# A change to a kernel

A Trainium2 kernel in Tile. Each change is traced through the code before it is run; then its result is given, and at the end why.

## The reference

~~~python
import jax, jax.numpy as jnp
from jax import lax
import numpy as np
D_MODEL = 1024
BATCH = 1
SEQ = 128
DEPTH = 2
DEC_BATCH = 1
DEC_SEQ = 512
PAST_LEN = 128
GRID_W = 64
N_MIXERS = 2
N_FOURIER_LAYERS = (DEPTH + 1) // 2
N_NA_LAYERS = DEPTH // 2
N_HEADS = 16
HEAD_DIM = D_MODEL // N_HEADS
N_FOURIER_GROUPS = 8
FOURIER_GROUP_DIM = D_MODEL // N_FOURIER_GROUPS
WIN_ROWS_MAX = 8
WIN_COLS = 16
D_FF = 2816
N_MOD = 9
RMS_EPS = 1e-6
kernel_name = "hybrid_fnet_natten_macaron_step"
def _rmsnorm(x, g):
    x32 = x.astype(jnp.float32)
    y = x32 * lax.rsqrt(jnp.mean(x32 * x32, axis=-1, keepdims=True) + RMS_EPS)
    return (y * g.astype(jnp.float32)).astype(x.dtype)
def _modulation(cond, w_mod, b_mod):
    m = jax.nn.silu(cond) @ w_mod + b_mod
    return m.reshape(cond.shape[0], N_MOD, D_MODEL)
def _modulated_prenorm(x, g, m, k):
    return _rmsnorm(x, g) * (1 + m[:, 3 * k + 1, None]) + m[:, 3 * k, None]
def _swiglu(h, w1, w2):
    gate, up = jnp.split(h @ w1, 2, axis=-1)
    return (jax.nn.silu(gate) * up) @ w2
def _half_ffn(x, m, k, g_pre, g_post, w1, w2):
    h = _modulated_prenorm(x, g_pre, m, k)
    return x + 0.5 * m[:, 3 * k + 2, None] * _rmsnorm(_swiglu(h, w1, w2), g_post)
def _fourier_mix(h, w_in, w_out):
    b, s, _ = h.shape
    u = (h @ w_in).reshape(b, s, N_FOURIER_GROUPS, FOURIER_GROUP_DIM)
    f = jnp.fft.fft2(u.astype(jnp.float32), axes=(1, 3), norm="ortho").real
    return f.astype(h.dtype).reshape(b, s, D_MODEL) @ w_out
def _split_heads(t):
    b, s, _ = t.shape
    return t.reshape(b, s, N_HEADS, HEAD_DIM).transpose(0, 2, 1, 3)
def _merge_heads(t):
    b, h, s, dh = t.shape
    return t.transpose(0, 2, 1, 3).reshape(b, s, h * dh)
def _qkv(h, w_qkv):
    q, k, v = jnp.split(h @ w_qkv, 3, axis=-1)
    return _split_heads(q) * (HEAD_DIM ** -0.5), _split_heads(k), _split_heads(v)
def _context_attention(q, k, v):
    s = jnp.einsum('bhqd,bhkd->bhqk', q, k).astype(jnp.float32)
    p = jax.nn.softmax(s, axis=-1).astype(v.dtype)
    return jnp.einsum('bhqk,bhkd->bhqd', p, v)
def _neighbourhood_attention(q, k, v, k_ctx, v_ctx, rpb, rows):
    b, h, s, dh = q.shape
    kh = min(WIN_ROWS_MAX, rows)
    qg = q.reshape(b, h, rows, GRID_W, dh)
    kg = k.reshape(b, h, rows, GRID_W, dh)
    vg = v.reshape(b, h, rows, GRID_W, dh)
    cols = jnp.arange(GRID_W)
    col_start = jnp.clip(cols - WIN_COLS // 2, 0, GRID_W - WIN_COLS)
    col_idx = col_start[:, None] + jnp.arange(WIN_COLS)[None, :]
    col_off = col_idx - cols[:, None] + (WIN_COLS - 1)
    n_loc = kh * WIN_COLS
    def row_block(r):
        rs = jnp.clip(r - kh // 2, 0, rows - kh)
        q_r = lax.dynamic_index_in_dim(qg, r, axis=2, keepdims=False)
        k_rows = lax.dynamic_slice_in_dim(kg, rs, kh, axis=2)
        v_rows = lax.dynamic_slice_in_dim(vg, rs, kh, axis=2)
        k_win = jnp.take(k_rows, col_idx, axis=3)
        v_win = jnp.take(v_rows, col_idx, axis=3)
        bias_rows = lax.dynamic_slice_in_dim(rpb, rs - r + (WIN_ROWS_MAX - 1), kh, axis=1)
        bias = jnp.take(bias_rows, col_off, axis=2).transpose(0, 2, 1, 3)
        s_loc = jnp.einsum('bhwd,bhiwjd->bhwij', q_r, k_win).astype(jnp.float32) + bias[None].astype(jnp.float32)
        s_ctx = jnp.einsum('bhwd,bhpd->bhwp', q_r, k_ctx).astype(jnp.float32)
        logits = jnp.concatenate([s_loc.reshape(b, h, GRID_W, n_loc), s_ctx], axis=-1)
        p = jax.nn.softmax(logits, axis=-1).astype(v.dtype)
        p_loc = p[..., :n_loc].reshape(b, h, GRID_W, kh, WIN_COLS)
        p_ctx = p[..., n_loc:]
        return (jnp.einsum('bhwij,bhiwjd->bhwd', p_loc, v_win)
                + jnp.einsum('bhwp,bhpd->bhwd', p_ctx, v_ctx))
    o = lax.map(row_block, jnp.arange(rows))
    return o.transpose(1, 0, 3, 2, 4).reshape(b, s, h * dh)
def setup_inputs(seed: int = 0) -> dict:
    key = jax.random.key(seed)
    ks = jax.random.split(key, 18)
    f32 = jnp.float32
    def nrm(k, shape, scale):
        return jax.random.normal(k, shape, f32) * scale
    return {
        "x_prompt": nrm(ks[0], (BATCH, SEQ, D_MODEL), 1.0),
        "x_sample": nrm(ks[1], (DEC_BATCH, DEC_SEQ, D_MODEL), 1.0),
        "cache_k": nrm(ks[2], (DEC_BATCH, N_NA_LAYERS, N_HEADS, PAST_LEN, HEAD_DIM), 1.0),
        "cache_v": nrm(ks[3], (DEC_BATCH, N_NA_LAYERS, N_HEADS, PAST_LEN, HEAD_DIM), 1.0),
        "c": nrm(ks[4], (DEC_BATCH, D_MODEL), 1.0),
        "c_ctx": nrm(ks[5], (D_MODEL,), 1.0),
        "w_mod": nrm(ks[6], (DEPTH, D_MODEL, N_MOD * D_MODEL), 0.5 * D_MODEL ** -0.5),
        "b_mod": nrm(ks[7], (DEPTH, N_MOD * D_MODEL), 0.01),
        "norm_pre": 1.0 + nrm(ks[8], (DEPTH, 3, D_MODEL), 0.02),
        "norm_post": 1.0 + nrm(ks[9], (DEPTH, 3, D_MODEL), 0.02),
        "ffn_w1": nrm(ks[10], (DEPTH, 2, D_MODEL, 2 * D_FF), D_MODEL ** -0.5),
        "ffn_w2": nrm(ks[11], (DEPTH, 2, D_FF, D_MODEL), D_FF ** -0.5),
        "four_w_in": nrm(ks[12], (N_FOURIER_LAYERS, D_MODEL, D_MODEL), D_MODEL ** -0.5),
        "four_w_out": nrm(ks[13], (N_FOURIER_LAYERS, D_MODEL, D_MODEL), D_MODEL ** -0.5),
        "na_w_qkv": nrm(ks[14], (N_NA_LAYERS, D_MODEL, 3 * D_MODEL), D_MODEL ** -0.5),
        "na_w_out": nrm(ks[15], (N_NA_LAYERS, D_MODEL, D_MODEL), D_MODEL ** -0.5),
        "na_rpb": nrm(ks[16], (N_NA_LAYERS, N_HEADS, 2 * WIN_ROWS_MAX - 1, 2 * WIN_COLS - 1), 0.02),
    }
def reference(x_prompt, x_sample, cache_k, cache_v, c, c_ctx, w_mod, b_mod, norm_pre, norm_post,
              ffn_w1, ffn_w2, four_w_in, four_w_out, na_w_qkv, na_w_out, na_rpb):
    rows = x_sample.shape[1] // GRID_W
    xp = x_prompt
    xs = x_sample
    new_k = []
    new_v = []
    for i in range(DEPTH):
        m_ctx = _modulation(c_ctx[None, :], w_mod[i], b_mod[i])
        m_lat = _modulation(c, w_mod[i], b_mod[i])
        xp = _half_ffn(xp, m_ctx, 0, norm_pre[i, 0], norm_post[i, 0], ffn_w1[i, 0], ffn_w2[i, 0])
        xs = _half_ffn(xs, m_lat, 0, norm_pre[i, 0], norm_post[i, 0], ffn_w1[i, 0], ffn_w2[i, 0])
        hp = _modulated_prenorm(xp, norm_pre[i, 1], m_ctx, 1)
        hs = _modulated_prenorm(xs, norm_pre[i, 1], m_lat, 1)
        j = i // N_MIXERS
        if i % N_MIXERS == 0:
            yp = _fourier_mix(hp, four_w_in[j], four_w_out[j])
            ys = _fourier_mix(hs, four_w_in[j], four_w_out[j])
        else:
            qp, kp, vp = _qkv(hp, na_w_qkv[j])
            new_k.append(kp)
            new_v.append(vp)
            yp = _merge_heads(_context_attention(qp, kp, vp)) @ na_w_out[j]
            qs, ks_, vs = _qkv(hs, na_w_qkv[j])
            ys = _neighbourhood_attention(qs, ks_, vs, cache_k[:, j], cache_v[:, j], na_rpb[j], rows) @ na_w_out[j]
        xp = xp + m_ctx[:, 5, None] * _rmsnorm(yp, norm_post[i, 1])
        xs = xs + m_lat[:, 5, None] * _rmsnorm(ys, norm_post[i, 1])
        xp = _half_ffn(xp, m_ctx, 2, norm_pre[i, 2], norm_post[i, 2], ffn_w1[i, 1], ffn_w2[i, 1])
        xs = _half_ffn(xs, m_lat, 2, norm_pre[i, 2], norm_post[i, 2], ffn_w1[i, 1], ffn_w2[i, 1])
    new_cache_k = jnp.stack(new_k, axis=1)
    new_cache_v = jnp.stack(new_v, axis=1)
    return (xp, xs, new_cache_k, new_cache_v)
_drawn_inputs = setup_inputs
def setup_inputs(seed=0):
    import zlib
    import numpy as np
    out = dict(_drawn_inputs(seed))
    spreads = {}
    factors = {'b_mod': 2.987, 'norm_post': 5.421, 'na_rpb': 8.0}
    for name, (base, spread) in spreads.items():
        noise = np.random.default_rng([zlib.crc32(name.encode()), seed]).standard_normal(out[name].shape)
        drawn = base * np.exp(spread * noise) if base else spread * noise
        out[name] = __import__('jax').numpy.asarray(drawn.astype(out[name].dtype))
    for name, factor in factors.items():
        out[name] = (out[name] * factor).astype(out[name].dtype)
    return out
~~~

## The kernel

This version passes the check below. Parts that the changes do not touch are left out, as marked.

~~~python
from contextlib import ExitStack
from functools import partial
import numpy as np
import concourse.bacc as bacc
import concourse.bass as bass
import concourse.tile as tile
from concourse import mybir
from concourse.bass_utils import run_bass_kernel_spmd
from concourse.masks import make_identity
F32 = mybir.dt.float32
F32R = mybir.dt.float32r
AF = mybir.ActivationFunctionType
ALU = mybir.AluOpType
PSUM = bass.MemoryType.PSUM
P = 128
D = 1024
NCH = D // P
LAT = 512
CTX = 128
TOK = LAT + CTX
HALF = TOK // 2
DEPTH = 2
DFF = 2816
NF = DFF // P
HEADS = 16
HD = 64
QUADS = 4
GRID_W = 64
ROWS = 8
WIN = 16
GROUP = 128
EPS = 1e-6
MASKED = -1e30
UNIT = 1024
NWU = 6
NRAW = 4
NBLK = 20
PE_MOD = 4
PE_AT = (0, 2, 3, 5)
SLICES = ((0, 4), (4, 8), (8, 12), (12, 16), (16, 22))
FAST = range(4, NF - 2)
BEHIND = (28, 20, 28, 28, 24, 0)
BANKS = {"main": 4, "score": 2, "turn": 1, "sum": 1}
TEMPS = {"square": (2, TOK), "total": (2, TOK), "rms": (2, 3 * P), "left": (4, 384), "right": (3, 384)}
SEGS = (
# ... lines 46 to 48 left out
SPAN = ((0, HALF), (HALF, TOK))
BOTH = ((0, 0), (1, 0), (0, 1), (1, 1))
BM = 896
KL = 640
QUERY_SEGS = (((0, HALF, 64),), ((HALF, 448, HALF + 64), (448, LAT, 0)))
KEY_SEGS = (((0, P, P), (P, HALF, 3 * P)), ((HALF, 384, HALF + 256), (384, LAT, 0)))
BLOCK_KEYS = (slice(0, 3), slice(3, 0, -1), slice(2, 5), slice(0, 5, 2))
BLOCK_BIAS = (slice(0, 5, 2), slice(3, 6), slice(4, 7), slice(3, 6))
TAKEN = (
    ((0, 448, 64, ((0, 3), (2, None))), (64, 0, 64, ((1, 0), (2, None)))),
    ((0, 64, P, ((0, 1), (1, None), (2, 0))),),
    ((0, 192, P, ((0, None), (1, 1), (2, 2))),),
    ((0, 320, P, ((0, 3), (1, None), (2, 2))),),
)
QKV_ORDER = [("q", 0), ("k", 0), ("q", 1), ("k", 1), ("v0", 1), ("v1", 1), ("v0", 0), ("v1", 0), ("v0", 1), ("v1", 1)]
for _c in range(2, NCH):
    QKV_ORDER += [("q", _c), ("k", _c)]
    if _c % 2 == 0 and _c > 2:
        QKV_ORDER += [("v0", _c // 2), ("v1", _c // 2)]
QKV = list(dict.fromkeys(QKV_ORDER))
def queries(pair, p0):
    return pair[0][:, p0 * LAT : (p0 + 1) * LAT]
class Hidden:
    def __init__(self, block, quads):
        self.new, self.quads, self.blocks = block, quads, {}
    def block(self, part, c, half):
        key = (part, c // 4, half) if self.quads else (part, c // 2)
        if key not in self.blocks:
            self.blocks[key] = self.new(F32R).rearrange("p (c t) -> p c t", c=4 if self.quads else 2)
        return self.blocks[key]
    def at(self, part, c, half, n=1):
        b = self.block(part, c, half)
        if self.quads:
            return b[:, c % 4 : c % 4 + n, :]
        lo, hi = SPAN[half]
        return b[:, c % 2 : c % 2 + n, lo:hi]
    def chunk(self, c, half):
        return self.at(0, c, half)[:, 0, :], self.at(1, c, half)[:, 0, :]
    def tokens(self, part, c, a, b):
        return self.block(part, c, 0)[:, c % 2, a:b]
class Kernel:
    def __init__(self, ctx, tc, io, subs=6):
        self.tc, self.nc, self.io, self.subs = tc, tc.nc, io, subs
        pool = lambda name, bufs, **k: ctx.enter_context(tc.tile_pool(name=name, bufs=bufs, **k))
# ... lines 93 to 106 left out
        self.now = 0.0
        self.side = [None, None]
        self.normed = [[True, True], [True, True]]
        self.woven = []
        self.latest = None
        self.xs = {}
        self.hs = {n: Hidden(self.ring, n % 3 != 1) for n in range(DEPTH * 3)}
        self.fast = {}
    def name(self, what):
        self.serial += 1
        return f"{what}_{self.serial}"
    def bank(self, kind="main"):
        return self.psum.tile([P, 512], F32, tag=kind, name=self.name(kind), bufs=BANKS[kind])
    def temp(self, kind):
        n, width = TEMPS[kind]
        return self.tmp.tile([P, width], F32, tag=kind, name=self.name(kind), bufs=n)
    def ring(self, dt):
        return self.blkp.tile([P, 2 * TOK], dt, tag="blk", name=self.name("ring"))
    def col(self, n):
        return self.small.tile([P, n], F32, tag=f"col{n}", name=self.name("col"))
    def raw_tile(self, src, width=UNIT):
        t = self.raw.tile([P, UNIT], F32, tag="raw", name=self.name("raw"))[:, :width]
        self.nc.sync.dma_start(out=t, in_=src)
        return t
    def unit(self, i, ahead=3):
        while self.sent <= min(i + ahead, len(self.units) - 1):
            self.split_done[self.sent] = self.send(*self.units[self.sent])
            self.sent += 1
        return self.split_done[i]
    def send(self, kind, src):
        nc, two, one = self.nc, slice(512, UNIT), slice(0, 512)
        at = slice(0, UNIT)
        if kind in ("plain", "block", "gate"):
            raw = self.raw_tile(src)
            self.fast["gate"] = raw
        elif kind == "sums":
            up, gate = self.raw_tile(src), self.fast["gate"]
            raw = self.raw.tile([P, UNIT], F32, tag="raw", name=self.name("sums"))
            nc.vector.tensor_tensor(raw[:, one], gate[:, one], up[:, one], op=ALU.add)
            nc.vector.tensor_tensor(up[:, one], up[:, one], up[:, two], op=ALU.add)
            nc.vector.tensor_tensor(raw[:, two], gate[:, one], up[:, one], op=ALU.add)
            self.fast["up"], self.fast["sums"] = up, raw
        elif kind == "up":
# ... lines 150 to 157 left out
        else:
            hi, lo = (self.wts.tile([P, UNIT], F32R, tag=tag, name=self.name(tag))[:, :n] for tag in ("hi", "lo"))
# ... lines 160 to 162 left out
        return hi, lo
    def behind(self, n=1):
        for _ in range(n):
            if self.background:
                self.background.pop(0)()
    def split(self, hi, lo, src):
        self.nc.scalar.activation(hi, src, AF.Copy)
        return self.nc.vector.tensor_tensor(lo, src, hi.bitcast(F32), op=ALU.subtract)
    def mm3(self, out, whi, wlo, xhi, xlo, start, stop, more=False):
        mm = partial(self.nc.tensor.matmul, skip_group_check=True) if more else self.nc.tensor.matmul
        mm(out, whi, xhi, start=start, stop=False)
        mm(out, whi, xlo, start=False, stop=False)
        self.latest = mm(out, wlo, xhi, start=False, stop=stop)
        self.tick(3 * 0.46 * max(256, out.free_size()))
    def tick(self, ns):
        self.now += ns
        for half in (0, 1):
            while self.side[half] and self.side[half][0] <= self.now:
                self.step(half)
        while self.woven and self.due <= self.now:
            self.due += self.pace
            self.woven.pop(0)()
    def step(self, half):
        due, gen = self.side[half]
        wait = next(gen, None)
        self.side[half] = None if wait is None else (max(due, 0) + wait, gen)
    def launch(self, half, gen, wait):
        assert self.side[half] is None
        self.normed[half] = [False, False]
        self.side[half] = (self.now + wait, gen)
    def finish(self, half):
        while self.side[half]:
            self.step(half)
    def proj(self, w, at, half, ktiles=NCH, kind="main"):
        ps = self.bank(kind)
        for k in range(ktiles):
            a = at(k)
            self.mm3(ps[:, :HALF], w[0][:, a : a + P], w[1][:, a : a + P], *self.h.chunk(k, half), k == 0, k == ktiles - 1)
        return ps
    def multi(self, ws, half):
        pss = [self.bank() for _ in ws]
        for k in range(NCH):
            a = k * P
            for w, ps in zip(ws, pss):
                self.mm3(ps[:, :HALF], w[0][:, a : a + P], w[1][:, a : a + P], *self.h.chunk(k, half),
                         k == 0, k == NCH - 1)
        return pss
    def setup(self):
        nc, io, keep = self.nc, self.io, self.keep
        self.y = keep.tile([P, NCH, TOK], F32, name="y")
        self.wide = keep.tile([P, 2, D], F32, name="wide")
        self.vec = keep.tile([P, DEPTH * 120], F32, name="vec")
        self.sk = keep.tile([P, NCH, 2], F32, name="sk")
        self.mod = keep.tile([P, DEPTH, 2, 72], F32, name="mod")
        self.coef = keep.tile([P, DEPTH, 3, 3, 2, NCH], F32, name="coef")
        self.ones = keep.tile([P, P], F32, name="ones")
        self.ident = keep.tile([P, P], F32, name="ident")
        self.eps = keep.tile([P, 1], F32, name="eps")
        self.junk = keep.tile([P, D], mybir.dt.bfloat16, name="junk")
# ... lines 222 to 237 left out
    def begin(self):
        nc, io = self.nc, self.io
# ... lines 240 to 249 left out
        ps = self.bank("turn")
        for n, (kind, j) in enumerate(order):
            if kind == "k" or len(late) >= 8:
                raw = self.ring(F32)[:, :UNIT]
            else:
                raw = self.wts.tile([P, UNIT], F32, tag=("hi", "lo")[len(late) % 2], name=self.name("first"))
# ... lines 256 to 282 left out
    def new_x(self, n):
        self.xs[n] = [self.ring(F32).rearrange("p (c t) -> p c t", c=2) for _ in range(NCH // 2)]
    def xpair(self, n, c, half):
        lo, hi = SPAN[half]
        return self.xs[n][c // 2][:, :, lo:hi]
    def bias_of(self, layer, idx):
        a = layer * 120 + idx * NCH
        return self.vec[:, a : a + NCH]
    def gain_of(self, layer, sub, post):
        a = layer * 120 + 72 + (24 if post else 0) + sub * NCH
        return self.vec[:, a : a + NCH]
    def gemv(self, raw, layer, j, conds=(0, 1)):
        for cond in conds:
            last = self.nc.vector.scalar_tensor_tensor(
                out=self.junk, in0=raw, scalar=1.0, in1=self.wide[:, cond, :],
                op0=ALU.mult, op1=ALU.mult, accum_out=self.mod[:, layer, cond, j : j + 1])
        return last
    def coefs(self, layer, idx, conds=(0, 1)):
        nc = self.nc
        sub, what = divmod(idx, 3)
        for cond in conds:
# ... lines 304 to 312 left out
            else:
                nc.vector.scalar_tensor_tensor(out=c, in0=m, scalar=1.0 if sub == 1 else 0.5,
                                               in1=self.gain_of(layer, sub, True), op0=ALU.mult, op1=ALU.mult)
    def pair(self, tile, c, half, n=2):
        lo, hi = SPAN[half]
        return tile[:, c : c + n, lo:hi]
    def sum_square(self, acc, src):
        nc = self.nc
        if acc is None:
            acc = self.temp("total").rearrange("p (c t) -> p c t", c=2)
            nc.scalar.activation(acc, src, AF.Square)
            return acc
        sq = self.temp("square").rearrange("p (c t) -> p c t", c=2)
        nc.scalar.activation(sq, src, AF.Square)
        nc.vector.tensor_tensor(acc, acc, sq, op=ALU.add)
        return acc
# ... lines 329 to 346 left out
    def inverse_rms(self, acc):
# ... lines 348 to 357 left out
        ps = self.bank("sum")
# ... lines 359 to 362 left out
        col = self.col(3)
# ... lines 364 to 366 left out
        ps = self.bank("sum")
# ... lines 368 to 376 left out
        return r
    def pre(self, layer, sub, half, acc=None):
        nc = self.nc
        first = acc is None
# ... lines 381 to 386 left out
        self.normed[half][1] = True
# ... lines 388 to 424 left out
        self.normed[half][0] = True
        return acc
    def ffn(self, layer, which, base, boundary):
# ... lines 428 to 431 left out
        quad = lambda t: t.rearrange("p (c t) -> p c t", c=4)
        def hidden(f, v, half):
            lo, hi = SPAN[half]
            self.split(g[f][:, 0, lo:hi], g[f][:, 1, lo:hi], v[:, :HALF])
# ... lines 436 to 461 left out
        def late(f, j, half):
# ... lines 463 to 476 left out
            return ps
        def part(i, k):
            return sums[i][0][:, k, :], sums[i][1][:, k, :]
        def combine(step):
            if step == 0:
                if n:
                    self.spilled = [self.dram.tile([P, 2 * TOK], F32, tag=f"spill{c}", name=self.name("spill"))
# ... lines 484 to 501 left out
        def w1_fast(f):
            g[f] = self.ring(F32R).rearrange("p (a t) -> p a t", a=2)
            u = base + self.w1_at[f]
            def product(ps, unit, at, x, start):
                w = self.unit(u + unit)
                for k in range(4):
                    a = at + k * P
                    self.mm3(ps[:, :HALF], w[0][:, a : a + P], w[1][:, a : a + P], *x(k), start and k == 0, k == 3, not start)
# ... lines 510 to 543 left out
        def seed(s, half, m):
            lo, hi = SPAN[half]
            ps = seeded[s, half, m] = self.bank()
            with self.tc.high_priority():
                nc.scalar.activation(ps[:, :HALF], self.y[:, m, lo:hi], AF.Copy)
# ... lines 549 to 563 left out
        for op, a, half in self.ffn_plan:
# ... lines 565 to 591 left out
        plan = []
        for half in (0, 1):
# ... lines 594 to 606 left out
        for half in (0, 1):
# ... lines 608 to 613 left out
        for op, v, half in plan:
# ... lines 615 to 626 left out
    def w2_tile(self, s, m, i):
        t = m * (SLICES[s][1] - SLICES[s][0]) + i
        return self.w2_at[s] + t // 8, t % 8 * P
    def list_units(self):
        io = self.io
        self.plan_ffn()
        self.bases = []
        for i in range(DEPTH):
            for sub in range(3):
                self.bases.append(len(self.units))
                if sub != 1:
                    for op, v, j in self.ffn_units:
                        if op == "w2":
                            self.units.append(("plain", io["w2"][i, sub // 2, v + j]))
                        elif op == "w1":
                            self.units.append(("block" if v in (3, NF - 1) else "plain", io["w1"][i, sub // 2, v, j]))
                        else:
                            self.units.append((op, None if v is None else io["w1"][i, sub // 2, v, j]))
                    continue
                if i == 0:
                    self.square_units("four_in")
                    self.units += [("plain", io["dft"][m]) for m in range(2)]
                    self.square_units("four_out")
                else:
                    self.units += [("plain", io["qkv"][QKV.index(key)]) for key in QKV_ORDER]
                    self.square_units("na_out")
    def square_units(self, name):
        self.units += [("block" if m >= NWU else "plain", self.io[name][m]) for m in range(NCH)]
    def out_proj(self, layer, base, boundary, rest=None):
        nc = self.nc
        acc = [None, None]
        order = [(m, h) for h in (0, 1) for m in range(NCH)]
        early = {}
        if rest:
            for k in range(NCH):
                if k == NCH - 1:
                    rest()
                for m, half in order[:4]:
                    if k == 0:
                        early[m, half] = self.bank()
                    w, a = self.unit(base + m), k * P
                    self.mm3(early[m, half][:, :HALF], w[0][:, a : a + P], w[1][:, a : a + P],
                             *self.h.chunk(k, half), k == 0, k == NCH - 1)
        for m, half in order:
            lo, hi = SPAN[half]
            ps = early.get((m, half)) or self.proj(self.unit(base + m), lambda k: k * P, half)
            y = self.y[:, m, lo:hi]
            nc.scalar.activation(y, ps[:, :HALF], AF.Copy)
            acc[half] = self.weigh(layer, 1, half, m, acc[half])
            if layer == 0 and half == 0 and m < 6:
                self.behind()
            if m == NCH - 1:
                boundary(half, acc[half])
    def fourier(self, base, boundary):
        nc = self.nc
        small = self.ring(F32)
# ... lines 683 to 713 left out
        for half in (0, 1):
# ... lines 715 to 744 left out
        def positions(g):
# ... lines 746 to 762 left out
            nc.vector.scalar_tensor_tensor(out=h.tokens(1, g, LAT, TOK), in0=pa[:, 384:512], scalar=fc,
                                           in1=h.tokens(0, g, LAT, TOK).bitcast(F32), op0=ALU.add, op1=ALU.subtract)
            self.split(h.tokens(0, g, 0, LAT), h.tokens(1, g, 0, LAT), y[:, :LAT])
        channels(0)
        for g in range(NCH):
# ... lines 768 to 770 left out
            if g < 6:
                self.behind()
        self.out_proj(0, base + NCH + 2, boundary)
    def weave(self, parts, ns):
        assert not self.woven
        self.woven = parts
        self.pace = ns / max(1, len(parts))
        self.due = self.now + self.pace
    def flush(self):
        while self.woven:
            self.woven.pop(0)()
    def attention(self, base, boundary):
        nc, io = self.nc, self.io
        self.cache = [self.ring(F32)[:, :D] for _ in range(2)]
        for i in range(2):
            nc.sync.dma_start(out=self.cache[i], in_=io["cache"][:, i])
        at = {key: base + n for n, key in enumerate(QKV_ORDER)}
        early = {key: base + QKV_ORDER.index(key) for key in QKV_ORDER}
        pairs, values, ctx_qk = {}, {}, {}
        def open_pair(c):
            pairs[c] = tuple(self.ring(F32R) for _ in range(3))
        sides = [(slice(64 * p0, 64 * p0 + 64), slice(64 - 64 * p0, 128 - 64 * p0)) for p0 in range(2)]
        def query(c, half, ps):
            qs = [queries(pairs[c], p0) for p0 in range(2)]
            base = SPAN[half][0]
            for lo, hi, to in QUERY_SEGS[half]:
                for p0, (rows, other) in enumerate(sides):
                    nc.scalar.activation(qs[p0][rows, to : to + hi - lo], ps[rows, lo - base : hi - base], AF.Copy,
                                         scale=HD ** -0.5)
            if half:
                ctx_qk[c] = self.temp("rms")
                for p0, (rows, other) in enumerate(sides):
                    q = ctx_qk[c][:, p0 * P : (p0 + 1) * P]
                    nc.gpsimd.memset(q[other], 0.0)
                    nc.scalar.activation(q[rows], ps[rows, LAT - HALF : HALF], AF.Copy, scale=HD ** -0.5)
            for lo, hi, to in QUERY_SEGS[half]:
                for p0, (rows, other) in enumerate(sides):
                    q = qs[p0][:, to : to + hi - lo]
                    nc.vector.scalar_tensor_tensor(out=q[other], in0=ps[rows, lo - base : hi - base], scalar=HD ** -0.5,
                                                   in1=q[rows].bitcast(F32), op0=ALU.mult, op1=ALU.subtract)
        def cached(c):
            for p0, (rows, other) in enumerate(sides):
                cache = self.cache[0][rows, c * P : (c + 1) * P]
                k = pairs[c][1 + p0][rows]
                nc.scalar.activation(k[:, 2 * P : 3 * P], cache, AF.Copy)
                nc.gpsimd.tensor_tensor(k[:, KL + 2 * P : KL + 3 * P], cache, k[:, 2 * P : 3 * P].bitcast(F32),
                                        op=ALU.subtract)
        def key(c, half, ps):
            ks = pairs[c][1:]
            base = SPAN[half][0]
            for lo, hi, to in KEY_SEGS[half]:
                for p0, (rows, other) in enumerate(sides):
                    nc.scalar.activation(ks[p0][rows, to : to + hi - lo], ps[rows, lo - base : hi - base], AF.Copy)
            for lo, hi, to in KEY_SEGS[half]:
                for p0, (rows, other) in enumerate(sides):
                    nc.vector.tensor_tensor(ks[p0][rows, KL + to : KL + to + hi - lo], ps[rows, lo - base : hi - base],
                                            ks[p0][rows, to : to + hi - lo].bitcast(F32), op=ALU.subtract)
            if half:
                kx = ctx_qk[c][:, 2 * P :]
                nc.vector.tensor_copy(kx, ps[:, LAT - HALF : HALF])
                nc.sync.dma_start(out=io["k_out"][c], in_=kx)
        def double(c):
            for p0, (rows, other) in enumerate(sides):
                k = pairs[c][1 + p0]
                nc.vector.tensor_copy(k[other], k[rows])
        def qk(c):
            open_pair(c)
            cached(c)
            for which, put in (("q", query), ("k", key)):
                for half in (0, 1):
                    ps = self.proj(self.unit(at[which, c]), lambda kk: kk * P, half)
                    with self.tc.high_priority():
                        put(c, half, ps)
            double(c)
        def v_tiles(quad, ts, at=at, bank="main"):
            if quad not in values:
                kind = ("total", "square")[quad % 2]
                values[quad] = [self.temp(kind).rearrange("p (t d) -> p t d", t=5) for _ in range(2)]
            w = [self.unit(at["v0", quad]), self.unit(at["v1", quad])]
            for t in ts:
                ps = self.bank(bank)
                for kk in range(NCH):
                    a = [self.h.tokens(part, kk, t * P, (t + 1) * P) for part in range(2)]
                    ww = w[kk // 4]
                    ws = slice((kk % 4) * 256, (kk % 4) * 256 + 256)
                    self.mm3(ps[:, :256], a[0], a[1], ww[0][:, ws], ww[1][:, ws], kk == 0, kk == NCH - 1)
                for i, v in enumerate(values[quad]):
                    nc.vector.tensor_copy(v[:, t, :], ps[:, i * P : (i + 1) * P])
                    if t == 4:
                        nc.sync.dma_start(out=io["v_out"][2 * quad + i], in_=v[:, t, :])
        for half in (0, 1):
            self.finish(half)
            if half == 0:
                for c in (0, 1):
                    open_pair(c)
                    cached(c)
            pss = self.multi([self.unit(base + i) for i in range(4)], half)
            for i, ps in enumerate(pss):
                with self.tc.high_priority():
                    (query, key)[i % 2](i // 2, half, ps)
            if half:
                double(0)
                double(1)
            for quad in (1, 0) if half == 0 else (0,):
                while half == 0 and not self.normed[1][1 - quad]:
                    self.step(1)
                v_tiles(quad, ((0, 1), (2, 3, 4))[half], at if half else early, "score")
        qk_ns, v_ns = 4 * 8 * 3 * 147.0, 5 * 8 * 3 * 118.0
        for c in range(NCH - 1):
            v_next = {0: 1, 3: 2, 5: 3}.get(c)
            self.weave(self.pair_parts(c, pairs[c], ctx_qk[c], values[c // 2][c % 2]),
                       (qk_ns if c else 0) + (v_ns if v_next else 0) - (0 if c else v_ns * 0.4))
            if c:
                qk(c + 1)
            if v_next:
                v_tiles(v_next, range(5) if c else (2, 3, 4))
            self.flush()
            self.behind(3 + (c < 3))
        parts = self.pair_parts(NCH - 1, pairs[NCH - 1], ctx_qk[NCH - 1], values[3][1])
        for c in range(NCH - 1):
            for half in (0, 1):
                self.split(self.h.at(0, c, half), self.h.at(1, c, half), self.pair(self.y, c, half, 1))
        self.weave(parts, 8000)
        def rest():
            self.flush()
            for half in (0, 1):
                self.split(self.h.at(0, NCH - 1, half), self.h.at(1, NCH - 1, half), self.pair(self.y, NCH - 1, half, 1))
        self.out_proj(1, base + len(QKV_ORDER), boundary, rest)
    def pair_parts(self, c, pair, qk, v):
        nc, io = self.nc, self.io
        ks = pair[1:]
        cache_v = self.cache[1][:, c * P : (c + 1) * P]
        state = {}
        def softmax(L, mx, w):
            sm = self.col(1)
            nc.vector.tensor_scalar_mul(mx, mx, -1.0)
            nc.scalar.activation(L[:, :w], state["in"], AF.Exp, bias=mx, accum_out=sm)
            nc.vector.reciprocal(sm, sm)
            nc.vector.tensor_scalar_mul(L[:, :w], L[:, :w], sm)
        def scores(p0, b):
            if b == 0:
                state["bm", p0] = self.raw_tile(io["bias"][2 * c + p0], BM)
            tiles = lambda x: x.rearrange("p (c t) -> p c t", t=P)
            ps = self.bank("score")
            o = tiles(ps[:, :384])
            q = queries(pair, p0)[:, b * P : (b + 1) * P]
            for part in range(2):
                nc.tensor.matmul(o, q, tiles(ks[p0])[:, 5 * part : 5 * part + 5][:, BLOCK_KEYS[b]],
                                 start=part == 0, stop=part == 1)
            L = self.temp("left")
            mx = self.col(1)
            nc.vector.tensor_tensor_reduce(out=tiles(L), in0=o, in1=tiles(state["bm", p0])[:, BLOCK_BIAS[b]],
                                           scale=1.0, scalar=-3e38, op0=ALU.add, op1=ALU.max, accum_out=mx)
            state["in"] = L
            softmax(L, mx, 384)
            state[p0, b] = L
        def turn(which, w):
            L = state.pop(which)
            pt = self.bank("turn")
            for i in range(w // P):
                nc.tensor.transpose(pt[:, i * P : (i + 1) * P], L[:, i * P : (i + 1) * P], self.ident)
            ptb = self.temp("right")
            nc.scalar.activation(ptb[:, :w], pt[:, :w], AF.Copy)
            state["t", which] = ptb
        def values(b):
            ptb = [state.pop(("t", (p0, b))) for p0 in range(2)]
            if b in (0, "c"):
                state["o"] = self.bank("sum")
            taken = ((0, 0, P, ((0, 4),)),) if b == "c" else TAKEN[b]
            for at, q0, nq, tiles in taken:
                for n, (i, k) in enumerate(tiles):
                    for p0 in range(2):
                        ds = slice(64 * p0, 64 * p0 + 64)
                        nc.tensor.matmul(state["o"][ds, q0 : q0 + nq], cache_v[:, ds] if k is None else v[:, k, ds],
                                         ptb[p0][:, i * P + at : i * P + at + nq], start=n == 0,
                                         stop=n == len(tiles) - 1)
            if b == 3:
                nc.vector.tensor_copy(self.y[:, c, :LAT], state["o"])
            if b == "c":
                nc.vector.tensor_copy(self.y[:, c, LAT:], state["o"][:, :P])
        def ctx_scores(p0):
            ps = self.bank("score")
            nc.tensor.matmul(ps[:, :P], qk[:, p0 * P : (p0 + 1) * P], qk[:, 2 * P :], start=True, stop=True)
            L = self.temp("left")
            mx = self.col(1)
            nc.vector.tensor_reduce(out=mx, in_=ps[:, :P], axis=mybir.AxisListType.X, op=ALU.max)
            state["in"] = ps[:, :P]
            softmax(L, mx, P)
            state[p0, "c"] = L
        blocks = [0, 1, 2, 3, "c"]
        both = lambda do: [partial(do, p0) for p0 in range(2)]
        parts = []
        for n in range(len(blocks) + 2):
            if n < len(blocks):
                b = blocks[n]
                parts += both(ctx_scores if b == "c" else lambda p0, b=b: scores(p0, b))
            if n >= 2:
                parts.append(partial(values, blocks[n - 2]))
            if 1 <= n <= len(blocks):
                b = blocks[n - 1]
                parts += both(lambda p0, b=b: turn((p0, b), P if b == "c" else 384))
        return parts
    def run(self):
        nc = self.nc
        self.list_units()
        self.setup()
        self.begin()
        for layer in range(DEPTH):
            for idx in range(9):
                if layer == 0 and idx < 2:
                    continue
                for f in range(NCH):
                    def job(layer=layer, idx=idx, f=f):
                        j = idx * NCH + f
                        self.gemv(self.raw_tile(self.io["w_mod_t"][layer, j]), layer, j)
                        if f == NCH - 1:
                            self.coefs(layer, idx)
                    self.background.append(job)
        for n in range(self.subs):
            layer, sub = divmod(n, 3)
            def chain(half, acc, n=n):
                last = n == self.subs - 1
                acc = yield from self.post(*divmod(n, 3), half, acc, last)
                if not last:
                    yield from self.pre(*divmod(n + 1, 3), half, acc)
            def boundary(half, acc, chain=chain):
                self.launch(half, chain(half, acc), 2000)
            self.h = self.hs[n]
            if sub == 1:
                self.xs[n + 1] = self.xs[n]
            if sub != 1:
                self.ffn(layer, sub // 2, self.bases[n], boundary)
            elif layer == 0:
                self.fourier(self.bases[n], boundary)
            else:
                self.attention(self.bases[n], boundary)
        assert self.subs < DEPTH * 3 or not self.background
        for half in (0, 1):
            self.finish(half)
def host_inputs(x_prompt, x_sample, cache_k, cache_v, c, c_ctx, w_mod, b_mod, norm_pre, norm_post,
                ffn_w1, ffn_w2, four_w_in, four_w_out, na_w_qkv, na_w_out, na_rpb):
    as_np = lambda a: np.asarray(a)
    cont = np.ascontiguousarray
    f32 = np.float32
    out = {}
    lat = as_np(x_sample).reshape(ROWS, GRID_W, D).transpose(1, 0, 2).reshape(LAT, D)
    x = np.concatenate([lat, as_np(x_prompt).reshape(CTX, D)], axis=0)
    out["x"] = cont(x.T.reshape(NCH, P, TOK).transpose(1, 0, 2))
    conds = np.stack([as_np(c).reshape(D), as_np(c_ctx).reshape(D)], axis=0)
    out["conds"] = cont(conds.reshape(2, NCH, P).transpose(2, 1, 0))
    out["cond_rows"] = conds
    vec = [np.concatenate([as_np(b_mod)[i].reshape(72, P), as_np(norm_pre)[i].reshape(24, P),
                           as_np(norm_post)[i].reshape(24, P)], axis=0) for i in range(DEPTH)]
    out["vec"] = cont(np.concatenate(vec, axis=0).T)
    wm = as_np(w_mod)
    out["w_mod_t"] = cont(wm.transpose(0, 2, 1).reshape(DEPTH, 72, P, D))
# ... lines 1027 to 1029 left out
    w2 = as_np(ffn_w2).reshape(DEPTH, 2, NF, P, NCH, P)
    parts = []
    for f0, f1 in SLICES:
        t = w2[:, :, f0:f1].transpose(0, 1, 4, 2, 3, 5).reshape(DEPTH, 2, f1 - f0, 8, P, P)
        parts.append(t.transpose(0, 1, 2, 4, 3, 5).reshape(DEPTH, 2, f1 - f0, P, UNIT))
    out["w2"] = cont(np.concatenate(parts, axis=2))
    square = lambda w, n: w.reshape(NCH, P, n, P).transpose(2, 1, 0, 3).reshape(n, P, UNIT)
    out["four_in"] = cont(square(as_np(four_w_in)[0], NCH))
    out["four_out"] = cont(square(as_np(four_w_out)[0], NCH))
# ... lines 1039 to 1041 left out
    wv = qkv[:, 2 * D :].reshape(2, 4, P, 4, 256).transpose(3, 0, 2, 1, 4).reshape(4, 2, P, UNIT)
    out["qkv"] = cont(np.stack([{"q": wq, "k": wk, "v0": wv[:, 0], "v1": wv[:, 1]}[kind][j] for kind, j in QKV]))
    ck = as_np(cache_k)[0, 0].reshape(NCH, 2, CTX, HD).transpose(1, 3, 0, 2).reshape(P, D)
    cv = as_np(cache_v)[0, 0].transpose(1, 0, 2).reshape(CTX, D)
    out["cache"] = cont(np.stack([ck, cv], axis=1))
    rpb = as_np(na_rpb)[0]
    bm = np.full((HEADS, P, BM), MASKED, f32)
# ... lines 1049 to 1052 left out
        for key0, tiles, col in (end, (0, (640, 384), 8 + qi // ROWS), (0, (640, 768), 8 + qi // ROWS)):
# ... lines 1054 to 1077 left out
OUTS = {"x_out": (P, NCH, TOK), "k_out": (NCH, P, CTX), "v_out": (NCH, CTX, P)}
def host_outputs(r):
    x = r["x_out"].transpose(1, 0, 2).reshape(D, TOK).T
    y_prompt = x[LAT:].reshape(1, CTX, D)
    y_sample = x[:LAT].reshape(GRID_W, ROWS, D).transpose(1, 0, 2).reshape(1, LAT, D)
    new_k = r["k_out"].reshape(HEADS, HD, CTX).transpose(0, 2, 1).reshape(1, 1, HEADS, CTX, HD)
    new_v = r["v_out"].reshape(NCH, CTX, 2, HD).transpose(0, 2, 1, 3).reshape(1, 1, HEADS, CTX, HD)
    return tuple(np.ascontiguousarray(a) for a in (y_prompt, y_sample, new_k, new_v))
def build(arrays, subs=6):
    nc = bacc.Bacc("TRN2", target_bir_lowering=False, num_devices=1, dynamic_dma_scratch_size=1024)
    io = {k: nc.dram_tensor(f"in_{k}", a.shape, mybir.dt.from_np(a.dtype), kind="ExternalInput").ap()
          for k, a in arrays.items()}
    for k, s in OUTS.items():
        io[k] = nc.dram_tensor(k, s, F32, kind="ExternalOutput").ap()
    with tile.TileContext(nc) as tc, ExitStack() as ctx:
        Kernel(ctx, tc, io, subs).run()
    return nc
def kernel(**inputs):
    arrays = host_inputs(**inputs)
    nc = build(arrays)
    r = run_bass_kernel_spmd(nc, [{f"in_{k}": a for k, a in arrays.items()}], core_ids=[0])
    return host_outputs(r.results[0])
~~~

## The check

Each version is built for the chip and then run in the instruction-level simulator with its race detector on. The run must end, and the outputs must be finite and agree with the reference within bounds. A version can fail by a data race, a semaphore race, a deadlock, NaN or inf, wrong values, a read of memory that it has not written, or a refusal by the build. The simulator fills memory that was never written with NaN and refuses most reads of bytes that still belong to an earlier tile. Tile gives a tile its slot at its first write; tiles of one tag take their slots in the order in which the code first writes them, while other ready work may be reordered; a deadlock over slots is found when the kernel is built.

## Change 1, to the kernel above

~~~diff
--- before.py
+++ after.py
@@ -63,8 +63,8 @@
 QKV_ORDER = [("q", 0), ("k", 0), ("q", 1), ("k", 1), ("v0", 1), ("v1", 1), ("v0", 0), ("v1", 0), ("v0", 1), ("v1", 1)]
 for _c in range(2, NCH):
     QKV_ORDER += [("q", _c), ("k", _c)]
-    if _c % 2 == 0 and _c > 2:
-        QKV_ORDER += [("v0", _c // 2), ("v1", _c // 2)]
+    if _c in (3, 5):
+        QKV_ORDER += [("v0", _c // 2 + 1), ("v1", _c // 2 + 1)]
 QKV = list(dict.fromkeys(QKV_ORDER))
 def queries(pair, p0):
     return pair[0][:, p0 * LAT : (p0 + 1) * LAT]
@@ -842,6 +842,11 @@
                     with self.tc.high_priority():
                         put(c, half, ps)
             double(c)
+        def v_out(quad, t, ps):
+            for i, v in enumerate(values[quad]):
+                nc.vector.tensor_copy(v[:, t, :], ps[:, i * P : (i + 1) * P])
+                if t == 4:
+                    nc.sync.dma_start(out=io["v_out"][2 * quad + i], in_=v[:, t, :])
         def v_tiles(quad, ts, at=at, bank="main"):
             if quad not in values:
                 kind = ("total", "square")[quad % 2]
@@ -854,86 +859,122 @@
                     ww = w[kk // 4]
                     ws = slice((kk % 4) * 256, (kk % 4) * 256 + 256)
                     self.mm3(ps[:, :256], a[0], a[1], ww[0][:, ws], ww[1][:, ws], kk == 0, kk == NCH - 1)
-                for i, v in enumerate(values[quad]):
-                    nc.vector.tensor_copy(v[:, t, :], ps[:, i * P : (i + 1) * P])
-                    if t == 4:
-                        nc.sync.dma_start(out=io["v_out"][2 * quad + i], in_=v[:, t, :])
-        for half in (0, 1):
-            self.finish(half)
-            if half == 0:
-                for c in (0, 1):
-                    open_pair(c)
-                    cached(c)
-            pss = self.multi([self.unit(base + i) for i in range(4)], half)
-            for i, ps in enumerate(pss):
-                with self.tc.high_priority():
-                    (query, key)[i % 2](i // 2, half, ps)
-            if half:
-                double(0)
-                double(1)
-            for quad in (1, 0) if half == 0 else (0,):
-                while half == 0 and not self.normed[1][1 - quad]:
-                    self.step(1)
-                v_tiles(quad, ((0, 1), (2, 3, 4))[half], at if half else early, "score")
-        qk_ns, v_ns = 4 * 8 * 3 * 147.0, 5 * 8 * 3 * 118.0
+                v_out(quad, t, ps)
+        def products(jobs, half=None):
+            todo = []
+            for job in jobs:
+                if job[0] == "v":
+                    quad, t = job[1:]
+                    todo.append((self.bank("score"), [self.unit(early["v0", quad]), self.unit(early["v1", quad])], t))
+                else:
+                    todo.append((self.bank(), self.unit(early[job]), None))
+            for k in range(NCH):
+                for ps, w, t in todo:
+                    if t is None:
+                        a = k * P
+                        self.mm3(ps[:, :HALF], w[0][:, a : a + P], w[1][:, a : a + P], *self.h.chunk(k, half),
+                                 k == 0, k == NCH - 1)
+                    else:
+                        a = [self.h.tokens(part, k, t * P, (t + 1) * P) for part in range(2)]
+                        ws = slice((k % 4) * 256, (k % 4) * 256 + 256)
+                        self.mm3(ps[:, :256], *a, w[k // 4][0][:, ws], w[k // 4][1][:, ws], k == 0, k == NCH - 1)
+            with self.tc.high_priority():
+                for job, (ps, w, t) in zip(jobs, todo):
+                    if t is None:
+                        {"q": query, "k": key}[job[0]](job[1], half, ps)
+                    else:
+                        v_out(job[1], t, ps)
+        steps = self.attend(pairs, ctx_qk, values)
+        period = lambda c: [part for step in steps[5 * c : 5 * c + 5] for part in step]
+        qk_ns, v_ns = 4 * 8 * 3 * 147.0, 8 * 3 * 118.0
+        self.finish(0)
+        for c in (0, 1):
+            open_pair(c)
+            cached(c)
+        products([("q", 0), ("k", 0), ("q", 1), ("k", 1)], 0)
+        for quad in (1, 0):
+            while not self.normed[1][1 - quad]:
+                self.step(1)
+            v_tiles(quad, (0, 1), early, "score")
+        self.finish(1)
+        products([("q", 0), ("k", 0), ("v", 0, 3), ("v", 0, 4)], 1)
+        double(0)
+        v_tiles(0, (2,), early, "score")
+        plan = {0: (1, (2, 3, 4)), 2: (2, (0, 1)), 3: (2, (2, 3, 4)), 4: (3, (0, 1)), 5: (3, (2, 3, 4))}
         for c in range(NCH - 1):
-            v_next = {0: 1, 3: 2, 5: 3}.get(c)
-            self.weave(self.pair_parts(c, pairs[c], ctx_qk[c], values[c // 2][c % 2]),
-                       (qk_ns if c else 0) + (v_ns if v_next else 0) - (0 if c else v_ns * 0.4))
+            quad, ts = plan.get(c, (0, ()))
+            self.weave(period(c), (qk_ns if c else qk_ns / 2) + len(ts) * v_ns)
+            if c in (3, 5):
+                v_tiles(quad, ts)
             if c:
                 qk(c + 1)
-            if v_next:
-                v_tiles(v_next, range(5) if c else (2, 3, 4))
+            else:
+                for which, put in (("q", query), ("k", key)):
+                    ps = self.proj(self.unit(early[which, 1]), lambda kk: kk * P, 1)
+                    with self.tc.high_priority():
+                        put(1, 1, ps)
+                double(1)
+            if ts and c not in (3, 5):
+                v_tiles(quad, ts)
             self.flush()
-            self.behind(3 + (c < 3))
-        parts = self.pair_parts(NCH - 1, pairs[NCH - 1], ctx_qk[NCH - 1], values[3][1])
-        for c in range(NCH - 1):
+        def parts_of(c):
             for half in (0, 1):
                 self.split(self.h.at(0, c, half), self.h.at(1, c, half), self.pair(self.y, c, half, 1))
-        self.weave(parts, 8000)
+        for c in range(NCH - 2):
+            parts_of(c)
+        steps[5 * NCH - 4].append(partial(parts_of, NCH - 2))
+        self.weave([part for step in steps[5 * NCH - 5 :] for part in step], 9000)
         def rest():
             self.flush()
-            for half in (0, 1):
-                self.split(self.h.at(0, NCH - 1, half), self.h.at(1, NCH - 1, half), self.pair(self.y, NCH - 1, half, 1))
+            parts_of(NCH - 1)
         self.out_proj(1, base + len(QKV_ORDER), boundary, rest)
-    def pair_parts(self, c, pair, qk, v):
+    def attend(self, pairs, ctx_qk, v):
         nc, io = self.nc, self.io
-        ks = pair[1:]
-        cache_v = self.cache[1][:, c * P : (c + 1) * P]
         state = {}
-        def softmax(L, mx, w):
+        def softmax(w, key, L, mx, src, sign):
             sm = self.col(1)
-            nc.vector.tensor_scalar_mul(mx, mx, -1.0)
-            nc.scalar.activation(L[:, :w], state["in"], AF.Exp, bias=mx, accum_out=sm)
+            nc.scalar.activation(L[:, :w], src, AF.Exp, bias=mx, scale=sign, accum_out=sm)
             nc.vector.reciprocal(sm, sm)
-            nc.vector.tensor_scalar_mul(L[:, :w], L[:, :w], sm)
-        def scores(p0, b):
+            state[key] = L, sm, w
+        def scores(c, b, p0):
             if b == 0:
                 state["bm", p0] = self.raw_tile(io["bias"][2 * c + p0], BM)
             tiles = lambda x: x.rearrange("p (c t) -> p c t", t=P)
             ps = self.bank("score")
             o = tiles(ps[:, :384])
-            q = queries(pair, p0)[:, b * P : (b + 1) * P]
+            q = queries(pairs[c], p0)[:, b * P : (b + 1) * P]
             for part in range(2):
-                nc.tensor.matmul(o, q, tiles(ks[p0])[:, 5 * part : 5 * part + 5][:, BLOCK_KEYS[b]],
-                                 start=part == 0, stop=part == 1)
+                k = tiles(pairs[c][1 + p0])[:, 5 * part : 5 * part + 5]
+                nc.tensor.matmul(o, q, k[:, BLOCK_KEYS[b]], start=part == 0, stop=part == 1)
             L = self.temp("left")
             mx = self.col(1)
             nc.vector.tensor_tensor_reduce(out=tiles(L), in0=o, in1=tiles(state["bm", p0])[:, BLOCK_BIAS[b]],
-                                           scale=1.0, scalar=-3e38, op0=ALU.add, op1=ALU.max, accum_out=mx)
-            state["in"] = L
-            softmax(L, mx, 384)
-            state[p0, b] = L
-        def turn(which, w):
-            L = state.pop(which)
+                                           scale=-1.0, scalar=3e38, op0=ALU.add, op1=ALU.min, accum_out=mx)
+            softmax(384, (c, b, p0), L, mx, L, -1.0)
+        def ctx_scores(c, b, p0):
+            ps = self.bank("score")
+            qk = ctx_qk[c]
+            nc.tensor.matmul(ps[:, :P], qk[:, p0 * P : (p0 + 1) * P], qk[:, 2 * P :], start=True, stop=True)
+            L = self.temp("left")
+            mx = self.col(1)
+            nc.vector.tensor_reduce(out=mx, in_=ps[:, :P], axis=mybir.AxisListType.X, op=ALU.max)
+            nc.vector.tensor_scalar_mul(mx, mx, -1.0)
+            softmax(P, (c, b, p0), L, mx, ps[:, :P], 1.0)
+        def scale(c, b):
+            for p0 in range(2):
+                L, sm, w = state[c, b, p0]
+                nc.scalar.activation(L[:, :w], L[:, :w], AF.Copy, scale=sm)
+        def turn(c, b, p0):
+            L, sm, w = state.pop((c, b, p0))
             pt = self.bank("turn")
             for i in range(w // P):
                 nc.tensor.transpose(pt[:, i * P : (i + 1) * P], L[:, i * P : (i + 1) * P], self.ident)
             ptb = self.temp("right")
             nc.scalar.activation(ptb[:, :w], pt[:, :w], AF.Copy)
-            state["t", which] = ptb
-        def values(b):
-            ptb = [state.pop(("t", (p0, b))) for p0 in range(2)]
+            state["t", c, b, p0] = ptb
+        def take(c, b):
+            ptb = [state.pop(("t", c, b, p0)) for p0 in range(2)]
+            cache_v = self.cache[1][:, c * P : (c + 1) * P]
             if b in (0, "c"):
                 state["o"] = self.bank("sum")
             taken = ((0, 0, P, ((0, 4),)),) if b == "c" else TAKEN[b]
@@ -941,35 +982,30 @@
                 for n, (i, k) in enumerate(tiles):
                     for p0 in range(2):
                         ds = slice(64 * p0, 64 * p0 + 64)
-                        nc.tensor.matmul(state["o"][ds, q0 : q0 + nq], cache_v[:, ds] if k is None else v[:, k, ds],
+                        nc.tensor.matmul(state["o"][ds, q0 : q0 + nq],
+                                         cache_v[:, ds] if k is None else v[c // 2][c % 2][:, k, ds],
                                          ptb[p0][:, i * P + at : i * P + at + nq], start=n == 0,
                                          stop=n == len(tiles) - 1)
             if b == 3:
                 nc.vector.tensor_copy(self.y[:, c, :LAT], state["o"])
             if b == "c":
                 nc.vector.tensor_copy(self.y[:, c, LAT:], state["o"][:, :P])
-        def ctx_scores(p0):
-            ps = self.bank("score")
-            nc.tensor.matmul(ps[:, :P], qk[:, p0 * P : (p0 + 1) * P], qk[:, 2 * P :], start=True, stop=True)
-            L = self.temp("left")
-            mx = self.col(1)
-            nc.vector.tensor_reduce(out=mx, in_=ps[:, :P], axis=mybir.AxisListType.X, op=ALU.max)
-            state["in"] = ps[:, :P]
-            softmax(L, mx, P)
-            state[p0, "c"] = L
-        blocks = [0, 1, 2, 3, "c"]
-        both = lambda do: [partial(do, p0) for p0 in range(2)]
-        parts = []
+        blocks = [(c, b) for c in range(NCH) for b in (0, 1, 2, 3, "c")]
+        steps = []
         for n in range(len(blocks) + 2):
+            parts = []
             if n < len(blocks):
-                b = blocks[n]
-                parts += both(ctx_scores if b == "c" else lambda p0, b=b: scores(p0, b))
-            if n >= 2:
-                parts.append(partial(values, blocks[n - 2]))
-            if 1 <= n <= len(blocks):
-                b = blocks[n - 1]
-                parts += both(lambda p0, b=b: turn((p0, b), P if b == "c" else 384))
-        return parts
+                c, b = blocks[n]
+                parts += [partial(ctx_scores if b == "c" else scores, c, b, p0) for p0 in range(2)]
+            before = partial(scale, *blocks[n - 1]) if 1 <= n <= len(blocks) else None
+            after = partial(take, *blocks[n - 2]) if n >= 2 else None
+            parts.append(lambda both=(before, after): [do() for do in both if do])
+            if before:
+                parts += [partial(turn, *blocks[n - 1], p0) for p0 in range(2)]
+            if n < 35 and (n % 5 < 3 or n in (3, 8, 13)):
+                parts.append(self.behind)
+            steps.append(parts)
+        return steps
     def run(self):
         nc = self.nc
         self.list_units()
~~~

### Trace

1. The hunks, in diff order.
 - `QKV_ORDER`: the v units of quads 2 and 3 move behind pairs 3 and 5. This affects unit indices and the `wts`/`raw` rings.
 - `v_out`: new helper holding the two copies and the `v_out` DMA.
 - `products`: replaces `multi` here and mixes q/k jobs (main banks) with v jobs (score banks).
 - Attention schedule: q1/k1 half 1 moves into period 0, v tiles are spread by `plan`, and `parts_of(6)` moves into `steps[36]`.
 - `pair_parts` becomes `attend`: one pipeline over 40 blocks, negated logits, `scale` on ScalarE, and `self.behind` as a part.

2. Unit indices by hand: 0 q0, 1 k0, 2 q1, 3 k1, 4/5 v1, 6/7 v0, 8/9 v1 again, 10 q2, 11 k2, 12 q3, 13 k3, 14/15 v2, 16 to 19 q4 k4 q5 k5, 20/21 v3, 22 to 25 q6 k6 q7 k7. For `_c = 3`, `_c // 2 + 1` is 2; for 5 it is 3. Units and the host array both go through `QKV.index(key)` and `QKV`, so contents follow the reordering. `early` gives v1 as 4/5 and `at` gives 8/9.

3. Is a weight unit used after its slot is due to another? `unit(i)` sends up to i+3.
 - Period 2 uses 12, 13, 14, 15. Period 3 begins with `v_tiles(quad, ts)` on 14/15, then 16/17.
 - Period 4 uses 18, 19, 20, 21. Period 5 begins with 20/21, then 22/23. Period 6 uses 24/25.
 - The largest index sent before 14 is reread is 18, and 14+6=20 comes later. The window holds.

4. The opening is tighter. `v_tiles(0, (0, 1), early)` wants units 6/7, and `unit(7)` sends through 10. Units 0/1 are still needed by `products([("q", 0), ("k", 0), ("v", 0, 3), ("v", 0, 4)], 1)`. Could unit 6 wait for unit 0 while unit 0's readers wait for 6? The q0 chain runs in its own main bank and reads only `h` and unit 0; no data edge joins it to the v chains, and Tile may reorder ready work. So even if unit 6 had to wait for unit 0, q0 could end, 6 land, k0 end, 7 land. Even if units 8/9 had to wait on 2/3, the last readers of those are the q1 and k1 `proj` calls of period 0, and these precede `v_tiles(1, (2, 3, 4))` in the code. No circle forms.

5. `raw` has `NRAW = 4` as its apparent depth. Raws of 6, 7, 8, 9 may all be pending. Raw 10 follows 6, bias p0 follows 7, bias p1 follows 8, and a gemv raw follows 9. Each bias tile is held until `scores(c, 3, p0)`. Does that call depend on a raw traced after the bias? It needs pairs[c], score banks and `left` slots. The `left` slots lead to `turn`, then `right`, then `take`, whose values belong to earlier periods (step 7). The new `self.behind` gemvs consume raws but feed none of this. No cycle is visible.

6. Temp slots in step n, in order: scores(n), scale(n-1), take(n-2), turn(n-1).
 - `left` has 4. Scores(n) takes indices 2n and 2n+1, replacing block n-2, which was turned in step n-1.
 - `right` has 3. Turn(n-1, 0) replaces block n-3's p1, taken in step n-1; turn(n-1, 1) replaces block n-2's p0, taken earlier in step n.
 - Score banks: each is released by its reduction or its Exp.
 - `col1`: `sm` now lives until `scale`. The depth is in `__init__`, not shown. Each `scale` half needs only its own L and `sm`, so even two slots drain, because p0's scaling does not wait on p1.

7. Values.
 - Quad 0 is complete before period 0: tiles 0, 1, then 3, 4 in `products`, then 2. Tiles 3/4 cover tokens 384 to 639, after `finish(1)`.
 - take(2,0) falls in step 12, and quad 1 was completed in period 0.
 - take(4,0) is step 22 (period 4); quad 2 was completed in period 3.
 - take(6,0) is step 32 (period 6); quad 3 was completed in period 5.
 - Slot reuse: quad 2 takes the `total` slots of quad 0, last read by take(1,"c") in step 11. Its first write comes in period 2 after qk(3), with step 11 woven well before that. Quad 3 likewise waits on take(3,"c") in step 21, and is first written in period 4 after qk(5).

8. `ctx_qk[c]` uses `rms` with 2 slots. Index 2, written in period 1, replaces index 0, whose reader `ctx_scores` was step 4. `ctx_qk[1]` is created by `put(1, 1, ps)` in period 0, before period 1. `double(1)` also precedes scores(1,0). Pair rings keep their earlier count.

9. Arithmetic. With op0 add and scale -1, L = -(s+bias); min from 3e38 gives mx = -max; Exp of `-1*L + mx` is exp(s+bias-max). A masked entry becomes +1e30, below 3e38, and its Exp is 0. This takes `scale` as applied after op0; the old `scale=1.0` does not show that, and the Trainium skill does not say, so some doubt stays. In the context path mx is negated explicitly and `sign` is 1.0. `softmax` arguments match its new order in both calls.

10. `nc.scalar.activation(L[:, :w], L[:, :w], AF.Copy, scale=sm)`: is a pointer scale legal? The Trainium skill's ScalarE activation page says scale and bias may be immediates or [128,1] per-partition operands. `sm` is [P,1] fp32 in SBUF, written by the reciprocal first. In-place use keeps L's shape, and Tile orders the engines.

11. The tail. `steps` has 42 entries; periods 0 to 6 use 0 to 34, and 35 to 41 are woven last. Step 36 holds take(blocks[34]) = (6,"c"), and the appended `parts_of(6)` follows it. `out_proj` reads chunk 6 at k=6: is the split traced earlier? Parts number 5+6+15+3+1 = 30, so pace is 300 ns; `parts_of(6)` is the eleventh, due at 3300 ns. Each `mm3` ticks 441.6 ns and four make one k, so k=6 starts at about 10600 ns. The split is traced in k=1. Chunk 5 ends with step 31 in period 6, ahead of the loop over 0 to 5; chunk 7 is split in `rest` after `flush`.

12. Background jobs: formerly 4+4+4+3+3+3+3 = 24; now 7*3 plus n in (3, 8, 13) = 24. The final assertion and the coefficients keep their supply.

13. PSUM. `products` opens two main and two score banks in half 1, each its own bank with start at k=0. `state["o"]` in the sum bank is allocated at b=0 and at "c", each after the previous copy; `inverse_rms` chains finish before the first take. By the Trainium skill's PSUM page a start matmul clears bits for its whole bank × quadrant, and no two open chains share one here: take's groups run one after another, with p0 on separate quadrants.

14. Weighing. No certain fault is found. The riskiest new access is the early `out_proj` read of chunk 6, closed by `steps[5 * NCH - 4].append(partial(parts_of, NCH - 2))` at 3300 ns. Residual risk lies in slot waits around units 6 to 9 and in the negated reduction. The forecast is a pass.

Verdict before the run: it passes the check (chance of passing: 82 in 100).

### Result

The version passed the check. It also gave the right result on a Trainium2 chip.

## Why change 1 passed

A near version gave wrong values:

~~~text
output 0 (1, 128, 1024): relative error 4.718e-01 (under 2e-2 is asked for); farthest at (0, 42, 291): 16.069778442382812 for 1.2829736471176147
output 1 (1, 512, 1024): relative error 6.396e-01 (under 2e-2 is asked for); farthest at (0, 89, 738): -6.547557353973389 for 12.362201690673828
output 2 (1, 1, 16, 128, 64): relative error 1.718e-06 (under 2e-2 is asked for); farthest at (0, 0, 9, 30, 52): -4.000898838043213 for -4.000909805297852
output 3 (1, 1, 16, 128, 64): relative error 1.711e-06 (under 2e-2 is asked for); farthest at (0, 0, 8, 30, 23): -3.0299367904663086 for -3.0299489498138428
~~~

From that version to this one:

~~~diff
--- before.py
+++ after.py
@@ -918,12 +918,14 @@
                 v_tiles(quad, ts)
             self.flush()
-        for c in range(NCH - 1):
+        def parts_of(c):
             for half in (0, 1):
                 self.split(self.h.at(0, c, half), self.h.at(1, c, half), self.pair(self.y, c, half, 1))
+        for c in range(NCH - 2):
+            parts_of(c)
+        steps[5 * NCH - 4].append(partial(parts_of, NCH - 2))
         self.weave([part for step in steps[5 * NCH - 5 :] for part in step], 9000)
         def rest():
             self.flush()
-            for half in (0, 1):
-                self.split(self.h.at(0, NCH - 1, half), self.h.at(1, NCH - 1, half), self.pair(self.y, NCH - 1, half, 1))
+            parts_of(NCH - 1)
         self.out_proj(1, base + len(QKV_ORDER), boundary, rest)
     def attend(self, pairs, ctx_qk, v):
~~~

The easiest place to break is the point at which attention's chunk 6 is split into `self.h` for the output projection. The steps form one pipeline over 40 blocks, and `take` runs two steps behind `scores`. Block 33, (6,3), is taken in `steps[35]` and writes `self.y[:, 6, :LAT]`. Block 34, (6,"c"), is taken in `steps[36]` and writes `self.y[:, 6, LAT:]`. Both are woven only after the period loop.

`steps[5 * NCH - 4].append(partial(parts_of, NCH - 2))` puts the split at the end of `steps[36]`, behind both copies. It falls due at 3300 ns and is traced at the tick of the eighth `mm3`, about 3533 ns. The k=6 products begin only after 24 `mm3` calls of 441.6 ns, about 10598 ns.

The near version split chunks 0 to 6 in `for c in range(NCH - 1):` before that weave. Chunk 6 was therefore read in program order ahead of its writes. Tile keeps the order in which conflicting accesses are traced, so the read got old finite contents: no race and no NaN. The message fits: outputs 0 and 1, which need the projection, are off by 0.47 and 0.64, while `k_out` and `v_out`, written earlier, agree to about 1.7e-06. The deciding rule comes from the code: a split must be traced after the last `take` of its chunk.

The trace in hindsight. The forecast was right. Step 11 decided it: `steps[36]`, the eleventh of 30 parts, 300 ns pace and k=6 near 10600 ns all recount correctly. 

The run settles step 9's doubt about the negated reduction and `scale=-1.0`, and step 10's pointer scale, on simulator and chip alike. It also settles that no slot deadlock arises in steps 3 to 6. Steps 3, 5 and 6 rested on pool depths in the left-out `__init__`, and step 13 on the left-out `inverse_rms`.

To carry over. When a software pipeline is carried across loop periods, find for each consumer of a finished chunk the step that holds that chunk's last write, and check that the consumer is traced after it and before its own readers.
